# A change to a kernel

A Trainium2 kernel in Tile. Each change is traced through the code before it is run; then its result is given, and at the end why.

## The inputs

From the reference program:

~~~python
D_MODEL = 1024
BATCH = 1
SEQ = 2048
DEPTH = 1
DEC_BATCH = 1
DEC_SEQ = 64
PAST_LEN = 1024
CHUNK = 64
D_POOL = D_MODEL // 2
N_POOL_GROUPS = 4
POOL_GROUP = D_POOL // N_POOL_GROUPS
POOL_WINDOWS = (2, 4, 8, 16)
POOL_BUF = max(POOL_WINDOWS) - 1
D_LSTM = D_MODEL - D_POOL
N_HEADS = 4
HEAD_DIM = D_LSTM // N_HEADS
D_MIX = D_POOL + D_LSTM
D_IN = D_POOL + 4 * D_LSTM + 2 * N_HEADS
D_FF = 2816
CONV_W = 3
CONV_BUF = CONV_W - 1
EPS = 1e-6
kernel_name = 'hymba_pool_mlstm_convffn_stream'
_drawn_inputs = setup_inputs
def setup_inputs(seed: int = 0) -> dict:
    key = jax.random.key(seed)
    ks = jax.random.split(key, 32)
    f32 = jnp.float32
    nrm = lambda k, s, sc: jax.random.normal(k, s, f32) * sc
    b_i = nrm(ks[0], (DEPTH, N_HEADS), 0.1)
    b_f = jnp.linspace(3.0, 6.0, N_HEADS, dtype=f32)[None, :] + nrm(ks[1], (DEPTH, N_HEADS), 0.1)
    return {
        'x_prompt': nrm(ks[2], (BATCH, SEQ, D_MODEL), 1.0),
        'x_sample': nrm(ks[3], (DEC_BATCH, DEC_SEQ, D_MODEL), 1.0),
        'state_pool': nrm(ks[4], (DEPTH, DEC_BATCH, POOL_BUF, D_POOL), 1.0),
        'state_mlstm_C': nrm(ks[5], (DEPTH, DEC_BATCH, N_HEADS, HEAD_DIM, HEAD_DIM), 0.1),
        'state_mlstm_n': nrm(ks[6], (DEPTH, DEC_BATCH, N_HEADS, HEAD_DIM), 0.1),
        'state_mlstm_m': jax.random.uniform(ks[7], (DEPTH, DEC_BATCH, N_HEADS), f32, 0.0, 1.0),
        'state_conv': nrm(ks[8], (DEPTH, DEC_BATCH, CONV_BUF, 2 * D_FF), 1.0),
        'c_prompt': nrm(ks[9], (BATCH, D_MODEL), 1.0),
        'c_sample': nrm(ks[10], (DEC_BATCH, D_MODEL), 1.0),
        'w_ada': nrm(ks[11], (DEPTH, D_MODEL, 6 * D_MODEL), 0.5 * D_MODEL ** -0.5),
        'b_ada': nrm(ks[12], (DEPTH, 6 * D_MODEL), 0.01),
        'g_norm1': 1.0 + nrm(ks[13], (DEPTH, D_MODEL), 0.05),
        'w_in': nrm(ks[14], (DEPTH, D_MODEL, D_IN), D_MODEL ** -0.5),
        'b_gate': jnp.concatenate([b_i, b_f], -1),
        'w_pool': nrm(ks[15], (DEPTH, N_POOL_GROUPS, POOL_GROUP, POOL_GROUP), POOL_GROUP ** -0.5),
        's_pool': 1.0 + nrm(ks[16], (DEPTH, D_POOL), 0.05),
        'g_head': 1.0 + nrm(ks[17], (DEPTH, D_LSTM), 0.05),
        'w_out': nrm(ks[18], (DEPTH, D_MIX, D_MODEL), D_MIX ** -0.5),
        'g_norm2': 1.0 + nrm(ks[19], (DEPTH, D_MODEL), 0.05),
        'w_up': nrm(ks[20], (DEPTH, D_MODEL, 2 * D_FF), D_MODEL ** -0.5),
        'w_conv': nrm(ks[21], (DEPTH, CONV_W, 2 * D_FF), CONV_W ** -0.5),
        'b_conv': nrm(ks[22], (DEPTH, 2 * D_FF), 0.01),
        'w_down': nrm(ks[23], (DEPTH, D_FF, D_MODEL), D_FF ** -0.5),
        'g_final': 1.0 + nrm(ks[24], (D_MODEL,), 0.05),
    }
def setup_inputs(seed=0):
    import zlib
    import numpy as np
    out = dict(_drawn_inputs(seed))
    spreads = {}
    factors = {'state_pool': 3.271,
     'state_mlstm_m': 7.52,
     's_pool': 5.561,
     'g_head': 8.0,
     'b_conv': 34.177,
     'state_conv': 4.354}
    for name, (base, spread) in spreads.items():
        noise = np.random.default_rng([zlib.crc32(name.encode()), seed]).standard_normal(out[name].shape)
        drawn = base * np.exp(spread * noise) if base else spread * noise
        out[name] = __import__('jax').numpy.asarray(drawn.astype(out[name].dtype))
    for name, factor in factors.items():
        out[name] = (out[name] * factor).astype(out[name].dtype)
    return out
~~~

## The kernel

This version passes the check below. Parts that the changes do not touch are left out, as marked.

~~~python
from contextlib import ExitStack
import numpy as np
import concourse.bass as bass
import concourse.tile as tile
from concourse import mybir
from concourse._compat import with_exitstack
F32 = mybir.dt.float32
F32R = mybir.dt.float32r
AF = mybir.ActivationFunctionType
ALU = mybir.AluOpType
PSUM = bass.MemoryType.PSUM
DRAM = bass.MemoryType.DRAM
# ... lines 13 to 50 left out
def tile_layer(ctx: ExitStack, tc: tile.TileContext, xT, vecs, cst, rst, w_mod, w_ada, c_rows, w_qkou, w_v, w_pool,
# ... lines 52 to 54 left out
    cp = ctx.enter_context(tc.tile_pool(name="cp", bufs=1))
    wp = ctx.enter_context(tc.tile_pool(name="wp", bufs=WB))
    large, small, third = [ctx.enter_context(tc.tile_pool(name=nm, bufs=b, space=PSUM))
                           for nm, b in (("pl", 4), ("ps", 2), ("pt", 2))]
    turn = {"mm": [large] * 4, "m2": [small, small, third, third]}
    def bank(nm, shape=(P, 512)):
        q = turn[nm]
        q.append(q.pop(0))
        return q[-1].tile(list(shape), F32, tag="bank", name=nm)
    dr = ctx.enter_context(tc.tile_pool(name="dr", bufs=1, space=DRAM))
# ... lines 65 to 68 left out
    rctx, actx = ExitStack(), ExitStack()
    fctx = ctx.enter_context(ExitStack())
    sp = rctx.enter_context(tc.tile_pool(name="sp", bufs=5, side="right"))
    gap = rctx.enter_context(tc.tile_pool(name="gap", bufs=1, side="right"))
    gap = gap.tile([P, 56], F32, tag="gap", name="gap")
    mx = rctx.enter_context(tc.tile_pool(name="mx", bufs=KD, side="right"))
    hp = actx.enter_context(tc.tile_pool(name="hp", bufs=KD))
    sm = actx.enter_context(tc.tile_pool(name="sm", bufs=2))
# ... lines 77 to 99 left out
    live = [0]
# ... lines 101 to 103 left out
    x0, c0 = [[t[:, i * GT:(i + 1) * GT] for t in [big(mx.tile([P, 2, TMAX], F32R, tag="mx", name=f"mx{k}"))
                                                  for k in range(4)] for i in range(2)] for _ in range(2)]
# ... lines 106 to 130 left out
        return wp.tile([P, WN], F32, tag="raw", name="raw", bufs=RB)
# ... lines 132 to 182 left out
    for g in range(NG):
# ... lines 184 to 188 left out
        o.segs = [(0, GT, 0)] + ([(GT, TMAX, 1)] if o.last else [])
# ... lines 190 to 192 left out
        for bi, (lo, hi) in enumerate(o.blks):
            for (a, b, s) in o.segs:
# ... lines 195 to 249 left out
        held = None
# ... lines 251 to 287 left out
        u.at = pos[0]
# ... lines 289 to 368 left out
            if at == 4 and not quiet and not spare:
                tick(3)
            if spare and at in (1, 3, 4, 6):
                tick(1)
        for i in (1, 3):
            tick(i)
        for gen in list(bg[2]):
            if next(gen, 0) == 0:
                bg[2].remove(gen)
    def hl_tile(k):
        return hp.tile([P, 2, TMAX], F32R, tag="hl", name=f"hl{k}")
    def mx_tile(k):
        return mx.tile([P, 2, TMAX], F32R, tag="mx", name=f"mx{k}")
    def split(dst, src, w):
        act.activation(dst[:, 0, :w], src, AF.Copy)
        dve.tensor_tensor(out=dst[:, 1, :w], in0=src, in1=dst[:, 0, :w].bitcast(F32), op=ALU.subtract)
    def sq_acc(ssum, src, T, first):
        if first:
            act.activation(ssum[:, :T], src, AF.Square)
        else:
            s = scr()
            act.activation(s[:, :T], src, AF.Square)
            dve.tensor_tensor(out=ssum[:, :T], in0=ssum[:, :T], in1=s[:, :T], op=ALU.add)
    def ssum_tile():
        return sp.tile([P, TMAX], F32, tag="ssum", name="ssum", bufs=1)
    def rstd_cols(sums, o, out):
        ps = m2_ps()
        for ti, (lo, n, s) in enumerate(o.chunks):
            for i, t in enumerate(sums):
                pe.matmul(ps[:n, ti:ti + 1], t[:, lo:lo + n], ones[:, 0:1], start=(i == 0), stop=(i == len(sums) - 1))
        for (a, b, n, s) in o.tsegs:
            dve.tensor_scalar(out=out[:n, a:b], in0=ps[:n, a:b], scalar1=1.0 / D, scalar2=EPS,
                              op0=ALU.mult, op1=ALU.add)
            pool.tensor_tensor(out=out[:n, a:b], in0=out[:n, a:b], in1=half[:n, :b - a], op=ALU.pow)
    def rstd_rows(ssum, o, out, done):
        pt, R = m2_ps(), scr()
        for ti, (lo, n, s) in enumerate(o.chunks):
            c, d = ti % 4 * 32, ti // 4 * P
            pe.matmul(pt[c:c + 32, d:d + n], ones[:, 0:32], ssum[:, lo:lo + n], start=True, stop=True)
        dve.tensor_copy(R[:, :P], pt[:, :P])
        if o.last:
            dve.tensor_copy(R[:32, P:P + TS], pt[:32, P:P + TS])
        yield
        pt = m2_ps()
        pe.transpose(pt[:, :P], R[:, :P], ident)
        if o.last:
            pe.transpose(pt[:TS, P:P + 32], R[:32, P:P + TS], ident[:32, :32])
        pv = pt.rearrange("p (c t) -> p c t", t=32)
        for (a, b, n, s) in o.tsegs:
            dve.tensor_scalar(out=out[:n, a:b], in0=pv[:n, a:b, 0], scalar1=1.0 / D, scalar2=EPS,
                              op0=ALU.mult, op1=ALU.add)
            pool.tensor_tensor(out=out[:n, a:b], in0=out[:n, a:b], in1=half[:n, :b - a], op=ALU.pow)
        done.append(1)
    def bcast(rs, o, box):
        rb = sp.tile([P, TMAX], F32, tag="rb", name="rb", bufs=1)
        dg = scr()
        dh = sp.tile([P, TMAX], F32R, tag="scr", name="dh")
        dl = sp.tile([P, TMAX], F32R, tag="scr", name="dl")
        for (a, b, n, s) in o.tsegs:
            lo = a * P
            w = (b - a) * n
            v = dg[:n, lo:lo + w].rearrange("p (t c) -> p t c", c=n)
            dve.tensor_tensor(out=v, in0=ident[:n, :n].unsqueeze(1).broadcast_to([n, b - a, n]),
                              in1=rs[:n, a:b].unsqueeze(2).broadcast_to([n, b - a, n]), op=ALU.mult)
            act.activation(dh[:n, lo:lo + w], dg[:n, lo:lo + w], AF.Copy)
            dve.tensor_tensor(out=dl[:n, lo:lo + w], in0=dg[:n, lo:lo + w], in1=dh[:n, lo:lo + w].bitcast(F32),
                              op=ALU.subtract)
        yield
        yield
        for (a, b, n, s) in o.tsegs:
            lo = a * P
            w = (b - a) * n
            ps = m2_ps()
            pe.matmul(ps[:, :w], ones_r[:n, :], dh[:n, lo:lo + w], start=True, stop=False)
            pe.matmul(ps[:, :w], ones_r[:n, :], dl[:n, lo:lo + w], start=False, stop=True)
            act.activation(rb[:, lo:lo + w], ps[:, :w], AF.Copy)
        box.append(rb)
        yield
    def modulate(dst, x, k, rb, G, sh, o):
        t = scr()
# ... lines 449 to 454 stand in the diff
    x2d = dr.tile([KD, P, NTOK], F32, tag="x2d", name="x2d")
    h2d = dr.tile([KD, P, FT], F32, tag="h2d", name="h2d")
    Bd = dr.tile([len(BN), 4, P, 2, FH], F32, tag="Bd", name="Bd")
    RS2 = cp.tile([P, NCH], F32, tag="RS2", name="RS2")
    pool.memset(RS2, 0.0)
    RF = cp.tile([P, 6], F32, tag="RF", name="RF")
    pool.memset(RF, 0.0)
    def load_x(k, o):
        x = scr()
        nc.sync.dma_start(out=x[:, :o.T], in_=xT[k, :, o.t0:o.t0 + o.T])
        return x
    def norm_apply(o, box, h):
        xs = [big(hl_tile(k)) for k in range(KD)]
        for k, x in enumerate(xs):
            nc.sync.dma_start(out=x[:, :o.T], in_=xT[k, :, o.t0:o.t0 + o.T])
        yield
        for k, x in enumerate(xs):
            d = hl_tile(k)
            modulate(d, x, k, box[0], G1, sh1, o)
            h.append(d)
            if k != 3:
                yield
    def stat2(o, ssum):
        out = RS2[:, 4 * o.g:4 * o.g + len(o.chunks)]
        for _ in range(12):
            yield
        rstd_cols([ssum], o, out)
        yield
    def outproj(o, mix, between):
        order = [4, 5, 6, 7, 3, 2, 1, 0]
        ssum = None if o.last else ssum_tile()
        now = Urgent(nc.vector)
        nx = [load_x(n, o) for n in (0, 1)]
        for rows in [(0, 1)] + [(n,) for n in range(2, KD)]:
            xs = nx
            Ws = [Row() for _ in rows]
            pss = [[mm_ps() for _ in o.blks] for _ in rows]
            if len(rows) == 1:
                gemm(pss[0], Ws[0], mix, o, order=order, ups=(4,))
            else:
                for W, ps in zip(Ws, pss):
                    gemm(ps, W, mix, o, ks=order[:6], order=order)
                quiet.clear()
                for W, ps in zip(Ws, pss):
                    gemm(ps, W, mix, o, ks=order[6:], order=order, late=1)
            nx = [load_x(rows[-1] + 1, o)] if rows[-1] + 1 < KD else []
            for n, x, ps in zip(rows, xs, pss):
                for (bi, pa, pb, a, b, s) in o.pieces:
                    now.scalar_tensor_tensor(out=x[:, a:b], in0=ps[bi][:, pa:pb], scalar=gt1(n, s), in1=x[:, a:b],
                                             op0=ALU.mult, op1=ALU.add)
                nc.sync.dma_start(out=x2d[n, :, o.t0:o.t0 + o.T], in_=x[:, :o.T])
            if rows[0] == 0:
                between()
                if o.last:
                    ssum = fscr("ssum")
            for n, x in zip(rows, xs):
                sq_acc(ssum, x[:, :o.T], o.T, n == 0)
        if o.last:
            bg[0].append(stat2(o, ssum))
        else:
            side.append(rstd_rows(ssum, o, RS2[:, 4 * o.g:4 * o.g + len(o.chunks)], []))
    fgroups = []
    for g in range(NFG):
        o = Grp()
        o.g, o.t0, o.T = g, g * FT, FT
        o.last = g == NFG - 1
        o.segs = [(0, TP - o.t0, 0), (TP - o.t0, FT, 1)] if o.last else [(0, FT, 0)]
        o.pieces = [(i, max(a, i * FH) - i * FH, min(b, i * FH + FH) - i * FH, max(a, i * FH), min(b, i * FH + FH), s)
                    for i in range(2) for (a, b, s) in o.segs if max(a, i * FH) < min(b, i * FH + FH)]
        fgroups.append(o)
    B = []
    def fscr(dt=F32):
        if dt in ("rb", "ssum"):
            return spare[0].tile([P, FT], F32, tag=dt, name=dt)
        return spare[0].tile([P, FT], dt, tag="fscr", name="fscr", bufs=4)
    spare = []
    class Sums:
        def __init__(self):
            self.tiles = {}
        def make(self, nm, j):
# ... lines 535 to 619 left out
        after = dict(B11=[(b11, b12, b11)], B22=[(b12, b22, b12), (b22, b22, b11)], T1=[(b21, b21, b22)])
# ... lines 621 to 670 left out
    if True:
        a1 = actx.enter_context(tc.tile_pool(name="a1", bufs=1))
        a2 = actx.enter_context(tc.tile_pool(name="a2", bufs=2))
# ... lines 674 to 850 left out
            pr = third.tile([P, 512], F32, tag="bank", name="pr")
# ... lines 852 to 863 left out
            p2 = [third.tile([P, 512], F32, tag="bank", name="p2") for _ in range(2)]
# ... lines 865 to 903 left out
        ET = mybir.EngineType
        WPT = a1.tile([P, 512], F32, tag="WPT", name="WPT")
        junk.append(a1.tile([P, 512], F32, tag="junk", name="junk"))
# ... lines 907 to 964 left out
        def gate_rows(o, gt, cols):
# ... lines 966 to 997 left out
            for (a, b, s) in o.segs:
# ... lines 999 to 1066 left out
        def lstm(o, hd, qko, va, cols, mix):
# ... lines 1068 to 1071 left out
            at = a2.tile([P, TMAX], F32, tag="at", name="at")
# ... lines 1073 to 1145 left out
            sf = sm.tile([P, 5], F32, tag="sf", name="sf")
            for (a, b, n, s) in o.tsegs:
                den = nd[:n, a:b, 128]
                dve.tensor_tensor(out=sf[:n, a:b], in0=den, in1=den, op=ALU.mult)
                dve.tensor_tensor(out=sf[:n, a:b], in0=sf[:n, a:b], in1=CL[:n, a:b, 2, hd], op=ALU.max)
                dve.scalar_tensor_tensor(out=sf[:n, a:b], in0=sf[:n, a:b], scalar=EPS, in1=sq[:n, a:b],
                                         op0=ALU.mult, op1=ALU.add)
                pool.tensor_tensor(out=sf[:n, a:b], in0=sf[:n, a:b], in1=half[:n, :b - a], op=ALU.pow)
                hs = nd[:n, a:b, 0:128]
                dve.tensor_tensor(out=hs, in0=hs, in1=sf[:n, a:b].unsqueeze(2).broadcast_to([n, b - a, P]),
                                  op=ALU.mult)
            def end():
                hp = scr()
                for (a, b, n, s) in o.tsegs:
                    lo, w = a * P, (b - a) * n
                    ph = m2_ps() if o.last else mm_ps()
                    for ti in range(a, b):
                        c0 = (ti - a) * n
                        pe.transpose(ph[:, c0:c0 + n], nd[:n, ti, 0:128], ident[:n, :n])
                    act.activation(hp[:, lo:lo + w], ph[:, :w], AF.Copy, scale=GH[:, hd:hd + 1])
                dve.scalar_tensor_tensor(out=hp[:, :T], in0=th[:, :T], scalar=1.0, in1=hp[:, :T],
                                         op0=ALU.add, op1=ALU.mult)
                split(mix, hp[:, :T], T)
            if hd < NH - 1:
                ends.append(end)
            else:
                for _ in range(5 - len(o.segs)):
                    yield
                end()
            yield
        def poolmix(o, gi, ps, mix):
            act, dve = Urgent(nc.scalar), Urgent(nc.vector)
            w = 2 << gi
            u = a1.tile([P, UE], F32, tag="u", name="u")
            s1 = a1.tile([P, UE], F32, tag="s1", name="s1")
            s2 = a1.tile([P, UE], F32, tag="s2", name="s2")
            E = UE if o.last else 16 + GT
            pool.tensor_copy(u[:, 0:16], UH[:, 0, gi, :])
            uo = (16, GT + 32)
            for (bi, pa, pb, a, b, s) in o.pieces:
                d0 = uo[s] + a - (GT if s else 0)
                act.activation(u[:, d0:d0 + b - a], ps[bi][:, pa:pb], AF.Copy)
            if o.last:
                pool.tensor_copy(u[:, 16 + GT:32 + GT], UH[:, 1, gi, :])
                pool.tensor_copy(PO[:, 0, gi, :], u[:, GT + 1:GT + 16])
                pool.tensor_copy(PO[:, 1, gi, :], u[:, UE - 15:UE])
            else:
                pool.tensor_copy(UH[:, 0, gi, :], u[:, GT:GT + 16])
            cur, sh, st = u, 1, 1
            bufs = [s1, s2]
            for i in range(gi + 1):
                nx = bufs[i % 2]
                dve.tensor_tensor(out=nx[:, st:E], in0=cur[:, st:E], in1=cur[:, st - sh:E - sh], op=ALU.add)
                cur = nx
                sh *= 2
                st += sh
            yield
            df = scr()
            for (a, b, s) in o.segs:
                d0 = uo[s]
                n = b - a
                if o.g == 0:
                    dve.tensor_tensor(out=df[:, 0:16], in0=cur[:, 16:32],
                                      in1=C[:, C_CNT + 16 * gi:C_CNT + 16 * gi + 16], op=ALU.mult)
                    dve.tensor_tensor(out=df[:, 0:16], in0=df[:, 0:16], in1=u[:, 16:32], op=ALU.subtract)
                    a, d0, n = 16, 32, n - 16
                dve.scalar_tensor_tensor(out=df[:, a:b], in0=cur[:, d0:d0 + n], scalar=1.0 / w, in1=u[:, d0:d0 + n],
                                         op0=ALU.mult, op1=ALU.subtract)
            split(mix, df[:, :o.T], o.T)
            yield
        def nothing():
            pass
        def leave():
            drain(1, 2, 3, 4)
            nc.sync.dma_start(out=o_pool, in_=PO)
            nc.sync.dma_start(out=o_C[:, 0], in_=SP[0])
            nc.sync.dma_start(out=o_C[:, 1], in_=SN)
            nc.sync.dma_start(out=o_m[0], in_=M[:, GT:GT + 1])
            nc.sync.dma_start(out=o_m[1], in_=M[:, TMAX + 1:TMAX + 2])
            actx.close()
# ... lines 1226 to 1231 stand in the diff
                bg[4].append(weight_sums())
            if o.g > 0:
                bg[3].append(ada(2 + o.g))
            if o.g == 0:
                with tc.manual_schedule(engines={ET.PE, ET.Activation, ET.DVE, ET.Pool}):
                    ps_v = first()
                    dve.tensor_copy(M[:, GT + 1:GT + 2], RV[:, 2:3])
                    dve.tensor_scalar(out=GH, in0=V[:, V_GH:V_GH + NH], scalar1=0.5, scalar2=None, op0=ALU.mult)
# ... lines 1240 to 1245 stand in the diff
            if o.g == 0:
                t = scr()
                nc.sync.dma_start(out=t[:P, :NH], in_=cst[:P, NCST + 512:NCST + 512 + NH])
                dve.tensor_copy(E_r, t[:P, :NH])
            if o.g == 0:
                bg[3].append(ada(2, quarter))
            if o.last:
                xs = [t[:, j * FH:(j + 1) * FH] for t in [big(mx_tile(k)) for k in range(4)] for j in range(3)]
            elif o.g:
                xs = rows_of(groups[o.g + 1])
            mix = [None] * NH + [mx_tile(NH + hd) for hd in range(NH)]
            box, hn = [], []
            q1 = None
            for hd in range(NH):
                qko = proj_qko(o, h, q1)
                q1 = proj_q(o, h) if o.g == 0 and hd == 0 else None
                if o.g == 0 and hd == 0:
                    xs = rows_of(groups[1])
                    t = scr()
                    tc.keep_in_program_order(nc.sync.dma_start(out=t[:, :512], in_=w_pool.rearrange("p g c -> p (g c)")))
                    for gi in range(4):
                        act.activation(WPT[:, gi * P:(gi + 1) * P], t[:, gi * P:(gi + 1) * P], AF.Copy,
                                       scale=V[:, V_SP + gi:V_SP + gi + 1])
                    side.append(fold())
                if o.g == 1 and hd == 0:
                    nc.sync.dma_start(out=SS, in_=st_C)
                    nc.sync.dma_start(out=UH[:, 1], in_=st_pool)
                if hd == 0:
                    drain(0)
                bg[0].append(lstm(o, hd, qko, va, cols, mix[4 + hd]))
                if hd == 0:
                    if o.last:
                        bg[1].append(norm_h(fgroups[0], xs, lambda dt: sp.tile([P, TMAX], dt, tag="scr", name="scr")))
                    else:
                        bg[1].append(norm1(groups[o.g + 1], xs, box))
            drain(3)
            while side:
                extra()
            quiet.append(1)
            mix[:NH] = [mx_tile(gi) for gi in range(NH)]
            for gi in U_ORDER:
                ps = proj(o, h)
                pg = poolmix(o, gi, ps, mix[gi])
                next(pg)
                bg[2].append(pg)
            drain(1)
            if o.last:
                outproj(o, mix, leave)
            else:
                bg[1].append(norm_apply(groups[o.g + 1], box, hn))
# ... lines 1296 to 1301 stand in the diff
    turn.update(mm=[third] * 2 + [large] * 4, m2=[small] * 2)
    PT = TP - fgroups[-1].t0
    EX = 2 + PT + 2 + TS
    UC = f1.tile([P, 2 * NF, 2], F32, tag="UC", name="UC")
    pool.memset(UC, 0.0)
    OC = f2.tile([P, 2, 2 * NF, 2], F32, tag="OC", name="OC")
    ahead[:] = [7, 4, WB, 1]
    live[0] = sum(u.w is not None for u in pend)
    todo = []
    def do(n=1):
        for _ in range(n):
            if todo:
                todo.pop(0)()
    def both_of(a, b):
        return lambda: (a(), b())
    def ext_tile(o, f, tag):
        ext = f1.tile([P, EX], F32, tag="e" + tag, name="e" + tag, bufs=EB)
        pool.tensor_copy(ext[:, 0:2], UC[:, f, :])
        if o.last:
            pool.tensor_copy(ext[:, PT + 2:PT + 4], V[:, V_SC + 2 * f:V_SC + 2 * f + 2])
        return ext
    def wc(j, f):
        return V[:, V_WC + 44 * j + f:V_WC + 44 * j + f + 1]
    def conv_scale(o, f, ext, tag):
        if o.last:
            pool.tensor_copy(OC[:, 0, f, :], ext[:, PT:PT + 2])
            pool.tensor_copy(OC[:, 1, f, :], ext[:, EX - 2:EX])
        else:
            pool.tensor_copy(UC[:, f, :], ext[:, FT:FT + 2])
        E = EX - 2 if o.last else FT
        t = f1.tile([P, EX], F32, tag="t", name="t" + tag, bufs=3)
        act.activation(t[:, :E], ext[:, 2:2 + E], AF.Identity, scale=wc(2, f), bias=V[:, V_BC + f:V_BC + f + 1])
        return t
    def conv_tap(o, f, ext, t, j):
        E = EX - 2 if o.last else FT
        dve.scalar_tensor_tensor(out=t[:, :E], in0=ext[:, j:j + E], scalar=wc(j, f), in1=t[:, :E],
                                 op0=ALU.mult, op1=ALU.add)
    def spans(o, half):
        return [(pa, pb, a + 2 + 2 * s) for (i, pa, pb, a, b, s) in o.pieces if i == half]
    later = []
    def behind():
        while later:
            later.pop(0)()
    def product(bk, Bo, nm, first):
        pump()
        settle()
        U = get_unit()
        if first:
            bk.start(FH)
        for kc in range(4):
            for pi, (a, b) in enumerate(PASSES):
                pe.matmul(bk.t[:, :FH], U[:, a, kc * P:(kc + 1) * P], Bo.at(nm, kc, b),
                          start=(first and kc == 0 and pi == 0), stop=(kc == 3 and pi == 2), skip_group_check=not first)
            if kc % 2:
                tick(0)
        live[0] -= 1
        behind()
    def plus(o, half, ext, u, bk):
        for (a, b, d) in spans(o, half):
            dve.tensor_tensor(out=ext[:, d:d + b - a], in0=bk.t[:, a:b], in1=u[:, a:b], op=ALU.add)
    def copied(o, half, ext, bk):
        for (a, b, d) in spans(o, half):
            act.activation(ext[:, d:d + b - a], bk.t[:, a:b], AF.Copy)
    class Bank:
        wide = 0
        def __init__(self):
            self.t = mm_ps()
        def start(self, w):
            self.wide = w
    free = []
    def take(seeded=False):
        while len(free) + len(used) < 6:
            free.append(Bank())
        i = next((i for i, bk in enumerate(free) if bk.wide >= FH), 0) if seeded else 0
        bk = free.pop(i)
        used.append(bk)
        if seeded and bk.wide < FH:
            pe.matmul(bk.t[:, :FH], ones_r, B[-1].at("B11", 0, 0), start=True, stop=True)
            bk.start(FH)
        return bk
# ... lines 1382 to 1424 left out
    class Pair:
# ... lines 1426 to 1503 left out
        def gate(self):
# ... lines 1505 to 1508 left out
            for (a, b, s) in self.o.segs:
# ... lines 1510 to 1567 left out
        def split_hi(self):
            self.d = f2.tile([P, 2, FT], F32R, tag="av", name="av", bufs=AVB)
            for (a, b, s) in self.o.segs:
                act.activation(self.d[:, 0, a:b], self.tg[:, a + 2 * s:b + 2 * s], AF.Copy)
            self.av[self.i] = self.d
        def split_lo(self):
            for (a, b, s) in self.o.segs:
# ... lines 1575 to 1599 left out
        tiles = [(t, min(P, FT - t)) for t in range(0, FT, P)]
# ... lines 1601 to 1620 left out
        tiles = [(t, min(P, hi - t)) for t in range(lo, hi, P)]
# ... lines 1622 to 1692 left out
    ET = mybir.EngineType
    fctx.enter_context(tc.manual_schedule(engines={ET.PE, ET.Activation, ET.DVE, ET.Pool}))
    def rows_add(o, n, lo, hi, bk):
        for (a, b, s) in o.segs:
# ... lines 1697 to 1790 left out
    for o in fgroups:
        Bo = B[o.g]
        held = None
        for pi, part in enumerate(PARTS[o.g]):
# ... lines 1795 to 1849 left out
            def down_end(n, bks, secs):
# ... lines 1851 to 1856 left out
                if ends and n == KD - 1:
                    sq7 = fscr()
                    for (a, b, s) in o.segs:
# ... lines 1860 to 1979 left out
~~~

## The check

Each version is built for the chip and then run in the instruction-level simulator with its race detector on. The run must end, and the outputs must be finite and agree with the reference within bounds. A version can fail by a data race, a semaphore race, a deadlock, NaN or inf, wrong values, a read of memory that it has not written, or a refusal by the build. The simulator fills memory that was never written with NaN and refuses most reads of bytes that still belong to an earlier tile. Tile gives a tile its slot at its first write; tiles of one tag take their slots in the order in which the code first writes them, while other ready work may be reordered; a deadlock over slots is found when the kernel is built.

## Change 1, to the kernel above

~~~diff
--- before.py
+++ after.py
@@ -449,6 +449,7 @@
         for (a, b, s) in o.segs:
             dve.scalar_tensor_tensor(out=t[:, a:b], in0=x[:, a:b], scalar=G[:, k, s:s + 1], in1=rb[:, a:b],
                                      op0=ALU.mult, op1=ALU.mult)
+        for (a, b, s) in o.segs:
             act.activation(dst[:, 0, a:b], t[:, a:b], AF.Identity, bias=sh(k, s))
             dve.scalar_tensor_tensor(out=dst[:, 1, a:b], in0=t[:, a:b], scalar=sh(k, s),
                                      in1=dst[:, 0, a:b].bitcast(F32), op0=ALU.add, op1=ALU.subtract)
@@ -1226,6 +1227,7 @@
             spare.append(fctx.enter_context(tc.tile_pool(name="f1", bufs=1)))
             B.append(Sums())
             bg[1].append(norm_sums(fgroups[0], B[0], fscr))
+        ctl = ExitStack()
         for o in groups:
             drain(1)
             if o.g == 1:
@@ -1240,6 +1242,7 @@
                     small_inputs()
                     cols = []
                     va = proj_v(o, h, cols)
+                ctl.enter_context(tc.manual_schedule(engines={ET.DVE}))
             else:
                 cols = []
                 va = proj_v(o, h, cols)
@@ -1296,6 +1299,7 @@
                 outproj(o, mix, nothing)
             h = hn
         drain(1, 2, 3, 4)
+        ctl.close()
         rctx.close()
     f1 = spare[0]
     f2 = fctx.enter_context(tc.tile_pool(name="f2", bufs=1, side="right"))
~~~

### Trace

1. The hunks in order.
 - `modulate`: the per-segment loop becomes two loops. It touches `t` (tag "scr", 5 slots), `x`, `rb`, both planes of `dst`, and engines DVE and Activation.
 - `ctl = ExitStack()` is made before the group loop.
 - In group 0, after the four-engine `with` block, `ctl` enters `tc.manual_schedule(engines={ET.DVE})`.
 - After the last `drain(1, 2, 3, 4)`, `ctl.close()` runs before `rctx.close()`. No shape, bank or tile is added.

2. `modulate`, one segment, (0, GT, 0). Before and after, the order is DVE multiply into `t`, Activation into `dst[:, 0]`, DVE into `dst[:, 1]`. The instructions are identical.

3. `modulate`, two segments, (0, GT, 0) and (GT, TMAX, 1). `t[:, 0:GT]` and `t[:, GT:TMAX]` are now both written first, then each is read with its own `sh(k, s)`. The ranges are disjoint, and `s` is rebound by the second loop, so each bias matches its segment. Could `dst` overlap `x`, so that the order matters? In `norm_apply`, `x` is `big(hl_tile(k))` and `d = hl_tile(k)`: separate tiles. Values are unchanged.

4. Slots of "hl" with `bufs=KD` and KD = 8. `norm_apply` takes eight tiles for `xs`, then d0 as the ninth and d7 as the sixteenth. With eight slots, d0 gets a slot when xs[0] is released, and so after the last read of xs[0]. In the old order with two segments, Activation's first write of d0 preceded the second segment's DVE read of xs[0]. With DVE held to code order, the DVE subtraction for segment 0 would wait for that Activation write, which would wait for a DVE read queued behind the subtraction.

5. Does the new code still have that cycle? Trip k=0: both DVE reads of xs[0] come first, xs[0] can be released, then Activation writes d0, then DVE writes plane 1. Trips k=3 and k=7 repeat this with xs[3] and xs[7]. The first loop needs only `x`, `rb`, `G` and a scr slot. The cycle is cut by the second `for (a, b, s) in o.segs:`.

6. Where the old tiles must go first: the loads of `xs` need the eight tiles of the current `h`. `norm_apply` is appended after the `U_ORDER` loop, whose `proj(o, h)` calls come earlier in code. Those TensorE reads depend on earlier work, not on the DVE instructions of `modulate`.

7. Do other tags close a cycle through DVE order? In `bcast`, `dg`, `dh` and `dl` take three scr slots. `dg` ends with the DVE subtraction in the same stage; `dh` and `dl` end with TensorE matmuls needing earlier Activation and DVE writes of them, and a bank for `ps`. `outproj` holds two loaded rows. After `nx`, rows 0, 1 and 2 are held and `sq_acc` adds one. `s` is released by the DVE add directly after its Square.

8. `poolmix` has "u", "s1" and "s2" at one slot each. Its first stage writes u and the window sums, and the second reads them. The visible tail of the tick code runs `next(gen, 0)` over `bg[2]`, which can place the second stage before the next `next(pg)`; the full calling path is left out.

9. `mix[:NH]` shares "mx", eight slots, with `xs`. Could a `mix` write wait for squares that wait for DVE? `drain(1)` follows the `U_ORDER` loop, so `norm1` may still be open there; its body and tick counts are left out. The printed `sq_acc` reads `src` only on Activation, which is not restricted, so no printed line closes a cycle.

10. PSUM: `rstd_rows` copies `pt` out directly after its matmuls, then takes a new bank. `outproj` for rows (0, 1) evacuates both rows right after the gemms. DVE code order delays no evacuation behind a consumer of a later bank in the printed lines. `lstm`'s middle is left out.

11. Contexts: the inner `with` ends before `ctl.enter_context`, so the two DVE schedules do not nest. `leave` closes `actx` with `ctl` open; that frees pools and removes no ordering. `ctl.close()` precedes the later `fctx` manual schedule. Semaphores remain generated from tile accesses, so a changed order does not drop a wait. The `Urgent` wrapper's effect under this schedule is left out.

12. Weighing: values and operands are unchanged. The only live fault class is a slot cycle found at build. The riskiest access is the first write of d0 over the slot of xs[0] in the two-segment group, closed by the split loop. Hidden generator stages leave some deadlock risk. The forecast is a pass.

Verdict before the run: it passes the check (chance of passing: 73 in 100).

### Result

The version passed the check.

## Why change 1 passed

A near version deadlocked:

~~~text
DeadlockException: Deadlock detected!
Tile u_7530 (needed by I-7533, InstTensorCopy from kernel.py::1183) is waiting for a slot of tag 'u' (without tag= or offset=, a tile's tag is its name) of pool 'a1' (bufs=1); all of that tag's slots are held by u_6039.
Tile hl0_5507 (needed by I-5510, InstActivation from kernel.py::452) is waiting for a slot of tag 'hl' of pool 'hp' (bufs=8); all of that tag's slots are held by hl0_5459, hl1_5460, hl2_5461, hl3_5462, hl4_5463, hl5_5464, hl6_5465, hl7_5466.
[cut]
~~~

From that version to this one:

~~~diff
--- before.py
+++ after.py
@@ -450,4 +450,5 @@
             dve.scalar_tensor_tensor(out=t[:, a:b], in0=x[:, a:b], scalar=G[:, k, s:s + 1], in1=rb[:, a:b],
                                      op0=ALU.mult, op1=ALU.mult)
+        for (a, b, s) in o.segs:
             act.activation(dst[:, 0, a:b], t[:, a:b], AF.Identity, bias=sh(k, s))
             dve.scalar_tensor_tensor(out=dst[:, 1, a:b], in0=t[:, a:b], scalar=sh(k, s),
~~~

The danger is the "hl" tag in `norm_apply`. `xs = [big(hl_tile(k)) for k in range(KD)]` fills all eight slots, so `d = hl_tile(k)` for k=0 needs xs[0] released.

In the group whose `o.segs` has two entries, the near version ran one loop: DVE multiply for segment 0, Activation write of `dst[:, 0, a:b]`, DVE write of `dst[:, 1, a:b]`, then the DVE multiply that reads `x` for segment 1. With `tc.manual_schedule(engines={ET.DVE})` the order of DVE is fixed. The segment 0 subtraction waits for the Activation write, that write waits for xs[0]'s slot, and xs[0] is still to be read by the segment 1 multiply queued behind the subtraction.

The message names this: `hl0_5507`, needed by the `InstActivation` I-5510, while `hl0_5459` to `hl7_5466` hold the slots. The "u" wait (`u_7530` behind `u_6039`) is likely a consequence of the stalled DVE queue.

The added `for (a, b, s) in o.segs:` puts both reads of `x` ahead of the first write of `dst`, so xs[k] can go before d_k is needed. The rule, that a tile gets its slot at first write and must wait for a release, comes from the check's text and the message. In the kernel before the change, no printed DVE order covered this code: the segment 1 multiply could be scheduled first.

On a chip. No chip run of this version is shown, and a pass in the simulator leaves that open.

The trace in hindsight. Steps 4 and 5 decided it: they found the exact "hl" cycle and the loop that cuts it, and the near version's message confirms both.

Steps 8 to 11 rested partly on left-out lines: the tick path, `norm1`, the middle of `lstm` and `Urgent`. The result settles their doubts for the build and the simulator: no "u", "mx", scr or PSUM cycle remains under the DVE order. Step 8's "u" worry appears in the near message, likely only downstream, since this version passes with `poolmix` unchanged.

To carry over. When an engine's order is fixed to code order, check each loop whose output tile takes the slot of its input tile: every read of the input on that engine must stand before the first instruction there that waits on the output's first write.
